# A change to a kernel

A Trainium2 kernel in Tile for eight cores. Each change is traced through the code before it is run; then its result is given, and at the end why.

## The inputs

From the reference program:

~~~python
D_MODEL = 2048
BATCH = 1
SEQ = 256
DEPTH = 1
N_META = 16
LN_EPS = 1e-5
ALPHA = (2 * DEPTH) ** 0.25
BETA = (8 * DEPTH) ** -0.25
POOL_WINDOWS = (2, 4, 8, 16)
N_POOL_GROUPS = len(POOL_WINDOWS)
POOL_GROUP_DIM = D_MODEL // 8
POOL_WIDTH = N_POOL_GROUPS * POOL_GROUP_DIM
SSD_HEAD_DIM = 64
SSD_WIDTH = 3 * D_MODEL // 2
SSD_HEADS = SSD_WIDTH // SSD_HEAD_DIM
SSD_GROUPS = 8
SSD_STATE = 128
CONV_K = 4
CHUNK = 128
DT_MIN = 0.001
DT_MAX = 0.1
CONV_DIM = SSD_WIDTH + 2 * SSD_GROUPS * SSD_STATE
MIX_WIDTH = POOL_WIDTH + SSD_WIDTH
IN_WIDTH = POOL_WIDTH + SSD_WIDTH + CONV_DIM + SSD_HEADS
PEER_HEADS = 8
PEER_NKEYS = 128
PEER_EXPERTS = PEER_NKEYS * PEER_NKEYS
PEER_TOPK = 16
PEER_QDIM = 256
PEER_BLOCK = 256
kernel_name = "hymba_pool_ssd_peer_deepnorm"
_first_inputs = setup_float32
_narrow_inputs = setup_float32
~~~

The reference program's inputs, by name, type and shape, before any split over the cores:

~~~text
x: bfloat16 [1, 256, 2048]
meta_tokens: bfloat16 [16, 2048]
ln_in_g: bfloat16 [2048]
ln_in_b: bfloat16 [2048]
w_in: bfloat16 [1, 2048, 9264]
pool_w: bfloat16 [1, 4, 256, 256]
pool_scale: bfloat16 [1, 1024]
conv_w: bfloat16 [1, 4, 5120]
conv_b: bfloat16 [1, 5120]
dt_bias: bfloat16 [1, 48]
A_log: bfloat16 [1, 48]
D_skip: bfloat16 [1, 48]
ssd_norm_g: bfloat16 [1, 3072]
w_out: bfloat16 [1, 4096, 2048]
ln1_g: bfloat16 [1, 2048]
ln1_b: bfloat16 [1, 2048]
peer_wq: bfloat16 [1, 2048, 2048]
peer_keys: bfloat16 [1, 2, 128, 128]
peer_u: bfloat16 [1, 16384, 2048]
peer_v: bfloat16 [1, 16384, 2048]
ln2_g: bfloat16 [1, 2048]
ln2_b: bfloat16 [1, 2048]
~~~

## The kernel

This version passes the check below.

~~~python
import math
import concourse.bass as bass
import concourse.tile as tile
from concourse import mybir
BF = mybir.dt.bfloat16
F32 = mybir.dt.float32
U32 = mybir.dt.uint32
AF = mybir.ActivationFunctionType
ALU = mybir.AluOpType
AX = mybir.AxisListType
D = 2048
ALPHA = 2.0 ** 0.25
EPS = 1e-5
G8 = [list(range(8))]
def input_shard_spec():
    A = ("core_a", "core_b", "hbm")
    return {
        "x": (None, A, None),
        "pool_w": (None, ("core_a", "core_b"), None, "hbm"),
        "pool_scale": (None, A),
        "dt_bias": (None, A),
        "A_log": (None, A),
        "D_skip": (None, A),
        "ssd_norm_g": (None, A),
        "peer_wq": (None, None, A),
        "peer_u": (None, A, None),
        "peer_v": (None, A, None),
    }
def kernel(tc, ins, outs):
    nc = tc.nc
    out = outs[0]
    V, S, T, P, SP = nc.vector, nc.scalar, nc.tensor, nc.gpsimd, nc.sync
    sb = tc.sbuf_pool(name="sb", bufs=1)
    ps = tc.psum_pool(name="ps", bufs=1)
    with sb as sb, ps as ps, tc.manual_schedule(engines={mybir.EngineType.PE}):
        _body(tc, nc, ins, out, V, S, T, P, SP, sb, ps)
def _body(tc, nc, ins, out, V, S, T, P, SP, sb, ps):
    def st(shape, dt, name, tag=None, bufs=None):
        kw = {}
        if tag is not None:
            kw["tag"] = tag
        if bufs is not None:
            kw["bufs"] = bufs
        return cur_pool[0].tile(shape, dt, name=name, **kw)
    cur_pool = [sb]
    early = tc.sbuf_pool(name="early", bufs=1)
    ep = early.__enter__()
    def ea(shape, dt, name, tag=None, bufs=None):
        cur_pool[0] = ep
        t = st(shape, dt, name, tag, bufs)
        cur_pool[0] = sb
        return t
    def pt(shape, dt, name, tag, bufs):
        return ps.tile(shape, dt, name=name, tag=tag, bufs=bufs)
    def po(name, shape=(128, 512), dt=F32):
        return pt(list(shape), dt, name, "o", 4)
    def ptr(name, shape=(128, 1024), dt=BF):
        return pt(list(shape), dt, name, "t", 2)
    def psm(name, shape=(128, 512), dt=F32):
        return pt(list(shape), dt, name, "s", 2)
    bulk = []
    def after(dma, ins):
        tc.add_manual_dep(
            dma.ins, ins.ins.name,
            mybir.DependencyInfo(mybir.DependencyClass.Sync, mybir.DependencyReason.DATA),
            reason="load order",
        )
        return dma
    def gated(dma, depth=4):
        if len(bulk) >= depth:
            after(dma, bulk[-depth])
        bulk.append(dma)
        return dma
    x3 = ea([128, 3, 256], BF, "x3")
    for c in range(2):
        (SP, S)[c].dma_start(out=x3[:, c, :], in_=ins["x"][0].rearrange("(c i) (q f) -> c q i f", c=2, q=8)[c])
    def rows(src):
        return src.rearrange("(q o f) -> q o f", o=1, q=8).to_broadcast([8, 16, 256])
    gin = st([128, 2, 256], BF, "gin")
    for i, nm in enumerate(("ln_in_g", "ln_in_b")):
        SP.dma_start(out=gin[:, i, :], in_=rows(ins[nm][:]))
    pid_v = V.partition_id()
    pair = (T.partition_id() // 2) * 2
    grp = pid_v // 2
    lag = 14 - grp * 2 - (grp // 2) * 2 - (grp // 3) * 6
    w_in = ins["w_in"][0].rearrange("(k p) c -> p k c", p=128)
    wBC = st([128, 2, 16, 128], BF, "wBC", tag="e")
    u_in = ins["peer_u"][0]
    usp = [st([128, 2, 2048], BF, f"us{g}", tag=f"uv{g}") for g in range(8)]
    PE_G = (1, 3, 4)
    wdt = ea([128, 16, 6], BF, "wdt")
    wxh = [st([128, 8, 384], BF, f"wx{i}", tag=f"ut{1 + i}") for i in range(2)]
    wzh = [st([128, 8, 384], BF, f"wz{i}", tag=f"ut{3 + i}") for i in range(2)]
    wpp = st([128, 16, 256], BF, "wp", tag="ut5")
    wp = wpp[:, 0:8, :].rearrange("p a b -> p (a b)").rearrange("p (k c) -> p k c", k=16)
    pall = wpp[:, 8:16, :]
    wo2 = [st([128, 2, 2048], BF, f"wo{i}", tag=f"ut{6 + i}") for i in range(2)]
    wo = [wo2[i // 2][:, i % 2, :] for i in range(4)]
    def load_u(g, wrap=lambda d: d):
        rows_ = u_in[g * 256:(g + 1) * 256, :]
        if g in PE_G:
            for s_ in range(2):
                for hq in range(2):
                    wrap(SP.dma_start(out=usp[g][:, s_, hq * 1024:(hq + 1) * 1024].rearrange("e (b f) -> e b f", b=4),
                                      in_=rows_[s_ * 128:(s_ + 1) * 128].rearrange("e (b h f) -> h e b f", b=4, h=2)[hq]))
        else:
            for b in range(4):
                wrap(SP.dma_start(out=usp[g][32 * b:32 * b + 32].rearrange("j s (g d) -> j (s g) d", g=4),
                                  in_=rows_[:, b * 512:(b + 1) * 512].rearrange("(g j) d -> j g d", j=32)))
    SP.dma_start(out=x3[:, 2, :], in_=ins["meta_tokens"][:, :].rearrange("i (q f) -> q i f", q=8))
    load_u(0)
    pid = SP.partition_id()
    SP.dma_start(out=wdt[:], in_=w_in[:, :, bass.ds(pid * 6 + 9216, 6)])
    PR = ea([34, 128], BF, "PR")
    V.memset(PR[:], 0.0)
    cw = ins["conv_w"][0]
    cb = ins["conv_b"][0]
    for i, nm in enumerate(("dt_bias", "A_log")):
        P.dma_start(out=PR[32 + i:33 + i, 0:64].rearrange("o (q r) -> o q r", q=2)[:, :, 0:6],
                    in_=ins[nm][0].rearrange("(o q h) -> o q h", o=1, q=1).to_broadcast([1, 2, 6]))
    P.dma_start(out=PR[20:23, :], in_=ins["ssd_norm_g"][0].rearrange("(m c) -> m c", m=3))
    P.dma_start(out=PR[23:24, :], in_=ins["pool_scale"][:, :])
    P.dma_start(
        out=PR[24:27, :].rearrange("m (h c) -> m h c", h=2),
        in_=ins["D_skip"][0].rearrange("(m h o) -> m h o", m=3, h=2).to_broadcast([3, 2, 64]),
    )
    def params():
        pid_s = S.partition_id()
        S.dma_start(out=PR[0:12, :], in_=cw[:, bass.ds(pid_s * 384, 384)].rearrange("k (m c) -> k m c", m=3))
        S.dma_start(out=PR[27:30, :], in_=cb[bass.ds(pid_s * 384, 384)].rearrange("(m c) -> m c", m=3))
        S.dma_start(out=PR[12:20, :], in_=cw[:, 3072:5120].rearrange("k (i q c) -> k i q c", i=2, q=8)
                    [:, :, bass.ds(pid_s, 1), :].rearrange("k i o c -> k i (o c)"))
        S.dma_start(out=PR[30:32, :], in_=cb[3072:5120].rearrange("(i q c) -> i q c", i=2, q=8)
                    [:, bass.ds(pid_s, 1), :].rearrange("i o c -> i (o c)"))
    pw = ea([128, 2, 128], BF, "pw")
    keys = st([128, 2, 128], BF, "keys")
    w_out = ins["w_out"][0]
    v_in = ins["peer_v"][0]
    ident = st([128, 128], BF, "ident")
    P.memset(ident[:], 0.0)
    P.affine_select(out=ident[:], in_=ident[:], compare_op=ALU.not_equal, fill=1.0, base=0,
                    pattern=[[-1, 128]], channel_multiplier=1)
    sel16 = st([128, 16], F32, "sel16")
    V.tensor_reduce(sel16[:], ident[:].rearrange("p (a b) -> p b a", b=16), axis=AX.X, op=ALU.add)
    bones = st([128, 128], F32, "bones")
    bones_i = V.tensor_scalar(bones[:].rearrange("p (a b) -> p a b", b=16), sel16[:].unsqueeze(1).to_broadcast([128, 8, 16]),
                    1.0 / D, None, op0=ALU.mult)
    gbox = [st([128, 8, 256], BF, f"gbox{i}", tag="part", bufs=2) for i in range(2)]
    wdt2 = gbox[1][:, 4:8].rearrange("p a b -> p (a b)").rearrange("p (k c) -> p k c", k=16)
    V.memset(wdt2, 0.0)
    one2 = ea([1, 2], F32, "one2")
    V.memset(one2[:], 1.0)
    nhalf = st([128, 2], F32, "nhalf")
    V.memset(nhalf[:], -0.5)
    warm = ea([1, 2], F32, "warm")
    S.activation(warm[:], one2[:], AF.Exp)
    hT = st([128, 18, 16, 16], BF, "hT", tag="hT")
    V.memset(hT[:, 0], 0.0)
    negm = ea([128, 128], BF, "negm")
    onesq32 = ea([128, 1], F32, "onesq32")
    V.memset(onesq32[:], 1.0)
    onesq = ea([128, 1], BF, "onesq")
    V.memset(onesq[:], 1.0)
    ones64 = ea([64, 1], F32, "ones64")
    V.memset(ones64[:], 1.0)
    ebase = st([128, 16], F32, "ebase")
    V.memset(ebase[:], math.e)
    def ln_sums(srcs, nm):
        C = len(srcs)
        sums = st([128, C, 2], F32, "sums" + nm)
        junk = st([128, 256], BF, "junk" + nm, tag="junk")
        for c, s in enumerate(srcs):
            if c == 0:
                V.tensor_reduce(sums[:, c, 0:1], s, axis=AX.X, op=ALU.add)
                V.scalar_tensor_tensor(out=junk[:], in0=s, scalar=1.0, in1=s, op0=ALU.mult, op1=ALU.mult,
                                       accum_out=sums[:, c, 1:2])
            else:
                junk2 = st([128, 256], BF, "junk2" + nm, tag="junk2")
                V.tensor_reduce(sums[:, c, 0:1], s, axis=AX.X, op=ALU.add)
                sum_s = S.activation(junk2[:], s, AF.Square, accum_out=sums[:, c, 1:2])
        return sums[:], (sum_s if C > 1 else None)
    def ln_scale(sums, C, nm):
        p = psm("ps_st" + nm)
        T.matmul(p[:, 0:2 * C], bones[:], sums.rearrange("p c t -> p (c t)"), start=True, stop=True)
        mu = st([128, C, 2], F32, "mu" + nm)
        pv = p[:, 0:2 * C].rearrange("p (c t) -> p c t", t=2)
        V.tensor_copy(mu[:, :, 0], pv[:, :, 0])
        V.tensor_scalar(mu[:, :, 1], pv[:, :, 1], EPS, None, op0=ALU.add)
        rs = st([128, C], F32, "rs" + nm)
        for c in range(C):
            b = V.scalar_tensor_tensor(out=rs[:, c:c + 1], in0=mu[:, c, 0:1], scalar=mu[:, c, 0:1],
                                       in1=mu[:, c, 1:2], op0=ALU.mult, op1=ALU.subtract, reverse1=True)
            P.tensor_tensor(rs[:, c:c + 1], rs[:, c:c + 1], nhalf[:, 0:1], op=ALU.pow)
        return mu[:, :, 0], rs, b
    def ln_center(src, mu, gb, tmp, b):
        with tc.issue_after(b.ins):
            V.scalar_tensor_tensor(out=tmp, in0=src, scalar=mu, in1=gb[:, 0, :], op0=ALU.subtract, op1=ALU.mult)
    def ln_out(tmp, rs, gb, dst):
        return V.scalar_tensor_tensor(out=dst, in0=tmp, scalar=rs, in1=gb[:, 1, :], op0=ALU.mult, op1=ALU.add)
    def tok_to_T(src, dst, nm, eng="V"):
        p = pt([128, 256], BF, "ps_T" + nm, "s", 2)
        for j in range(2):
            T.transpose(p[:, j * 128:(j + 1) * 128], src[:, j * 128:(j + 1) * 128], ident[:])
        cp = S.copy if eng == "S" else V.tensor_copy
        return cp(dst.rearrange("c (q j) i -> c j q i", j=2), p[:, 0:256].rearrange("c (j q i) -> c j q i", j=2, q=8))
    uT2 = [st([128, 16, 256], BF, f"uT{g}", tag=f"ut{g}") for g in range(8)]
    todo = [(2 * g + s_, hf) for g in PE_G for s_ in range(2) for hf in range(2)]
    def ufill(pat, tag="t"):
        for e in pat[:len(todo)]:
            a, hf = todo.pop(0)
            p = pt([128, 1024], BF, f"ps_ut{a}{hf}", tag, 2 if tag == "t" else 4)
            cols = usp[a // 2][:, a % 2, hf * 1024:(hf + 1) * 1024].rearrange("e (p r) -> e r p", r=8)
            for j in range(8):
                T.transpose(p[:, j * 128:(j + 1) * 128], cols[:, j], ident[:])
            dst = uT2[a // 2][:, hf * 8:hf * 8 + 8, (a % 2) * 128:(a % 2 + 1) * 128]
            src = p[:].rearrange("p (j e) -> p j e", j=8)
            if e == "S":
                S.copy(dst, src)
            else:
                V.tensor_copy(dst, src)
    def udve(a):
        g, s_ = a // 2, a % 2
        src = usp[g][:, s_, :].bitcast(F32).rearrange("p (g h i c) -> p h g c i", g=4, h=2, i=32)
        dst = uT2[g][:].rearrange("p k e -> p (k e)").bitcast(F32).rearrange(
            "p (h c s g j) -> p s h g c j", h=2, c=4, s=2, g=4)[:, s_]
        for h in range(2):
            V.transpose(dst[:, h], src[:, h])
    def ukey(g, kk, s_):
        if g in PE_G:
            return uT2[g][:, kk, s_ * 128:(s_ + 1) * 128]
        v = uT2[g][:].rearrange("p k e -> p (k e)").rearrange("p (c e t) -> p c t e", c=8, t=2)
        return v[:, kk // 2, kk % 2, s_ * 128:(s_ + 1) * 128]
    def bcast(dst, src, pat, stream=None, ns=3000, **kw):
        with tc.collective(replica_groups=G8, shared_outs=[dst], sems=1, stream=stream) as cc:
            (r,) = cc.sems
            n = cc.remote_dma_broadcast_einops(dst, src, remote_sem=r, **pat, **kw)
            cc.wait_inc(r, n, acquire=[dst], expected_ns=ns)
    def allgather(dst, src, pat, **kw):
        bcast(dst, src, {"repeat": pat}, **kw)
    def alltoall(dst, src, pat, **kw):
        bcast(dst, src, {"rearrange": pat}, **kw)
    with tc.issue_after(bones_i.ins):
        sm0, sum_s = ln_sums([x3[:, 0], x3[:, 1]], "0")
    with tc.issue_after(sum_s.ins):
        params()
    mu0, rs0, b0 = ln_scale(sm0, 2, "0")
    tmp0 = st([128, 2, 256], F32, "tmp0", tag="tmpf")
    hb = st([128, 2, 256], BF, "hb")
    mine0 = st([128, 2, 16, 16], BF, "mine0", tag="mine", bufs=1)
    for c in range(2):
        ln_center(x3[:, c], mu0[:, c:c + 1], gin, tmp0[:, c], b0)
    tmpm = ea([128, 256], F32, "tmpm", tag="yf", bufs=2)
    for c in range(2):
        ln_out(tmp0[:, c], rs0[:, c:c + 1], gin, hb[:, c])
    hTt = hT[:, 2:18].rearrange("p (r c) k i -> p c r k i", c=2)
    for c in range(2):
        last = tok_to_T(hb[:, c], mine0[:, c], f"0{c}")
        allgather(hTt[:, c], mine0[:, c], "R p k i -> S p R k i", stream=c)
    rest = tc.issue_after(last.ins)
    rest.__enter__()
    V.tensor_copy(wdt2[:, :, 0:6], wdt[:])
    V.tensor_copy(wdt2[:, :, 32:38], wdt[:])
    smm, _ = ln_sums([x3[:, 2]], "m")
    mum, rsm, bm = ln_scale(smm, 1, "m")
    hm = ea([128, 256], BF, "hm")
    ln_center(x3[:, 2], mum[:, 0:1], gin, tmpm[:], bm)
    hml = ln_out(tmpm[:], rsm[:, 0:1], gin, hm[:])
    with tc.issue_after(hml.ins):
        for a in range(2):
            udve(a)
    h_own = st([128, 2, 256], F32, "h_own", tag="res")
    for c in range(2):
        V.scalar_tensor_tensor(out=h_own[:, c], in0=tmp0[:, c], scalar=rs0[:, c:c + 1], in1=gin[:, 1, :],
                               op0=ALU.mult, op1=ALU.add)
    for h in range(2):
        after(gated(SP.dma_start(out=wxh[h][:], in_=w_in[:, h * 8:h * 8 + 8, bass.ds(pid * 384 + 4096, 384)])), last)
    for i in range(2):
        gated(SP.dma_start(out=wBC[:, i], in_=w_in[:, :, bass.ds(pid * 128 + (7168 + 1024 * i), 128)]))
    gated(SP.dma_start(out=wp, in_=w_in[:, :, bass.ds(pid * 128, 128)]))
    load_u(1, gated)
    for h in range(2):
        gated(SP.dma_start(out=wzh[h][:], in_=w_in[:, h * 8:h * 8 + 8, bass.ds(pid * 384 + 1024, 384)]))
    gated(SP.dma_start(out=pw[:], in_=ins["pool_w"][0, 0].rearrange("(k p) d -> p k d", p=128)))
    g1 = st([128, 2, 256], BF, "g1")
    g2 = st([128, 2, 256], BF, "g2")
    for t, a, b in ((g1, "ln1_g", "ln1_b"), (g2, "ln2_g", "ln2_b")):
        for i, nm in enumerate((a, b)):
            gated(SP.dma_start(out=t[:, i, :], in_=rows(ins[nm][0])))
    load_u(2, gated)
    gated(SP.dma_start(out=wo[0], in_=w_out[bass.ds(pid * 128, 128), :]))
    for i in range(3):
        gated(SP.dma_start(out=wo[1 + i], in_=w_out[bass.ds(pid * 384 + (1024 + 128 * i), 128), :]))
    gated(SP.dma_start(out=keys[:], in_=ins["peer_keys"][0].rearrange("i k c -> k i c")))
    load_u(3, gated)
    P.memset(negm[:], 0.0)
    P.affine_select(out=negm[:], in_=negm[:], compare_op=ALU.is_ge, fill=-30000.0, base=0,
                    pattern=[[1, 128]], channel_multiplier=-1)
    coef = ea([128, 8, 4], F32, "coef")
    for g in range(4):
        for j in range(4):
            val = 0.5 ** (g + 1) if j == 3 else float(g > j)
            P.memset(coef[:, 2 * g:2 * g + 2, j], val)
    iot_i = st([128, 128], mybir.dt.int32, "iot_i")
    P.iota(iot_i[:], pattern=[[1, 128]], base=0, channel_multiplier=0)
    iot_f = st([128, 16], F32, "iot_f")
    iot_b = st([128, 128], BF, "iot_b")
    V.tensor_copy(iot_b[:], iot_i[:])
    V.tensor_copy(iot_f[:], iot_i[:, 0:16])
    cf = ea([128, 1, 4], F32, "cf")
    V.tensor_copy(cf[:], coef[:, bass.ds(pid_v, 1), :])
    selm = ea([128, 8], BF, "selm")
    cs3 = ea([128, 272], BF, "cs3")
    V.memset(cs3[64:128, :], 0.0)
    nselm = ea([128, 8], BF, "nselm")
    V.tensor_tensor(selm[:], ident[:, 0:8], ident[:, 32:40], op=ALU.add)
    V.tensor_scalar(nselm[:], selm[:], -1.0, None, op0=ALU.mult)
    rest.__exit__(None, None, None)
    def proj(pview, w_of_k, lo):
        for k in range(16):
            T.matmul(pview, w_of_k(k), hT[:, lo:18, k, :], start=(k == 0), stop=(k == 15))
    pdt = po("ps_dt")
    pdv = pdt[0:64, 0:288].rearrange("c (r t) -> c r t", r=18)
    for par in range(2):
        lo, n = (2, 8) if par == 0 else (1, 9)
        if par == 1:
            tok_to_T(hm[:], hT[:, 1], "m", "S")
            pp = ptr("ps_PR")
            T.transpose(pp[:, 0:34], PR[:], ident[0:34, 0:34])
        for k in range(16):
            T.matmul(pdv[:, lo:lo + 2 * n - 1:2, :], wdt2[:, k, :], hT[:, lo:lo + 2 * n - 1:2, k, :],
                     start=(k == 0), stop=(k == 15))
    PC = ea([128, 34], F32, "PC")
    V.tensor_copy(PC[:], pp[:, 0:34])
    PH = ea([128, 32], F32, "PH")
    V.tensor_scalar(PH[:], pp[:, 0:32], 0.5, None, op0=ALU.mult)
    bc_f = PC[0:64, 32:34]
    S.activation(bc_f[:, 1:2], bc_f[:, 1:2], AF.Exp)
    V.tensor_scalar(bc_f[:, 1:2], bc_f[:, 1:2], -1.0, None, op0=ALU.mult)
    ubox = ea([128, 5, 288], BF, "ubox")
    V.memset(ubox[:, :, 0:16], 0.0)
    u_sb = [ubox[:, m] for m in range(5)]
    ngh = PH[:, 20:23]
    pscl = PC[:, 23:24]
    Dc = PC[:, 24:27]
    ab = ea([64, 272], F32, "ab")
    S.activation(ab[:], pdt[0:64, 16:288], AF.Abs, bias=bc_f[:, 0:1])
    S.activation(ab[:], ab[:], AF.Exp, scale=-1.0)
    S.activation(ab[:], ab[:], AF.Ln, bias=1.0)
    dt = ea([64, 272], F32, "dt")
    V.tensor_scalar(dt[:], pdt[0:64, 16:288], bc_f[:, 0:1], 0.0, op0=ALU.add, op1=ALU.max)
    V.tensor_tensor(dt[:], dt[:], ab[:], op=ALU.add)
    ad = ab
    V.tensor_scalar(ad[:], dt[:], bc_f[:, 1:2], None, op0=ALU.mult)
    cs = ea([64, 272], F32, "cs")
    V.tensor_tensor_scan(cs[:], ones64[:].to_broadcast([64, 272]), ad[:], 0.0, op0=ALU.mult, op1=ALU.add)
    V.tensor_copy(cs3[0:64, :], cs[:])
    V.tensor_tensor(cs3[32:64, :], cs[32:64, :], cs3[32:64, :], op=ALU.subtract)
    dtb = ea([32, 272], BF, "dtb")
    V.tensor_copy(dtb[:], dt[0:32, :])
    xc = [ea([128, 272], BF, f"xc{m}") for m in range(5)]
    wsel = [lambda k, m=m: wxh[k // 8][:, k % 8, m * 128:(m + 1) * 128] for m in range(3)]
    wsel += [lambda k: wBC[:, 0, k, :], lambda k: wBC[:, 1, k, :]]
    def inproj(m, p):
        S.copy(u_sb[m][:, 16:288], p[:, 0:272])
        acc = ea([128, 272], F32, f"acc{m}", tag="acc", bufs=2)
        cols = [(k * 3 + m) if m < 3 else 12 + k * 2 + (m - 3) for k in range(4)]
        S.activation(acc[:], p[:, 0:272], AF.Identity, scale=PH[:, cols[3]:cols[3] + 1], bias=PH[:, 27 + m:28 + m])
        for k in range(3):
            V.scalar_tensor_tensor(out=acc[:], in0=u_sb[m][:, 13 + k:285 + k], scalar=PH[:, cols[k]:cols[k] + 1],
                                   in1=acc[:], op0=ALU.mult, op1=ALU.add)
        th = ea([128, 272], BF, f"th{m}", tag="th", bufs=2)
        S.activation(th[:], acc[:], AF.Tanh)
        V.scalar_tensor_tensor(out=xc[m][:], in0=th[:], scalar=1.0, in1=acc[:], op0=ALU.add, op1=ALU.mult)
    pus = [po(f"ps_u{m}") for m in range(3)]
    for h in range(2):
        for m in range(3):
            for k in range(8 * h, 8 * h + 8):
                T.matmul(pus[m][:, 0:272].rearrange("c (r t) -> c r t", r=17), wsel[m](k), hT[:, 1:18, k, :],
                         start=(k == 0), stop=(k == 15))
    for m in range(3):
        inproj(m, pus[m])
    for m in range(3, 5):
        p = po(f"ps_u{m}")
        proj(p[:, 0:272].rearrange("c (r t) -> c r t", r=17), wsel[m], 1)
        inproj(m, p)
    blocks = ((0, 128), (128, 128), (256, 16))
    pd = ptr("ps_dtT")
    for i, (o, n) in enumerate(blocks):
        T.transpose(pd[0:n, i * 32:(i + 1) * 32], dtb[:, o:o + n], ident[0:32, 0:32])
    dtc = ea([128, 3, 6], F32, "dtc")
    V.tensor_copy(dtc[:, 0:2, :], pd[:, 0:64].rearrange("p (b h) -> p b h", b=2)[:, :, 0:6])
    V.tensor_copy(dtc[0:16, 2, :], pd[0:16, 64:70])
    pn = psm("ps_ncs")
    for i, (o, n) in enumerate(blocks):
        T.matmul(pn[0:n, i * 8:i * 8 + 8], cs3[:, o:o + n], nselm[:], start=True, stop=True)
    ncs = ea([128, 3, 8], F32, "ncs")
    V.tensor_copy(ncs[:, 0:2, :].rearrange("p a b -> p (a b)"), pn[:, 0:16])
    V.tensor_copy(ncs[0:16, 2, :], pn[0:16, 16:24])
    Bt, Ct = xc[3], xc[4]
    CB = ea([128, 400], BF, "CB")
    CBc = ea([16, 16], BF, "CBc")
    def cb():
        pcb = po("ps_cb")
        T.matmul(pcb[:, 0:256], Bt[:, 0:128], Ct[:, 16:272], start=True, stop=True)
        T.matmul(pcb[:, 256:400], Bt[:, 128:256], Ct[:, 128:272], start=True, stop=True)
        T.matmul(pcb[0:16, 400:416], Bt[:, 256:272], Ct[:, 256:272], start=True, stop=True)
        V.tensor_copy(CB[:], pcb[:, 0:400])
        V.tensor_copy(CBc[:], pcb[0:16, 400:416])
    hbox = st([128, 4096], BF, "hbox", tag="h1T")
    Mh = hbox[:, 0:2400].rearrange("p (h l) -> p h l", h=6)
    Mc = ea([128, 6, 16], BF, "Mc")
    def decay(h):
        lsel = selm[:, h:h + 1].to_broadcast([128, 128])
        p = po(f"ps_m{h}")
        T.matmul(p[:, 0:256], lsel, cs3[:, 16:272], start=True, stop=False)
        T.matmul(p[:, 0:112], ident[:], negm[:, 16:128], start=False, stop=True)
        T.matmul(p[:, 256:400], lsel, cs3[:, 128:272], start=True, stop=False)
        T.matmul(p[:, 256:384], ident[:], negm[:], start=False, stop=True)
        T.matmul(p[:, 400:416], lsel, cs3[:, 256:272], start=True, stop=False)
        T.matmul(p[:, 400:416], ident[:], negm[:, 0:16], start=False, stop=True)
        q = p[0:16, 400:416]
        S.activation(Mh[:, h, 0:256], p[:, 0:256], AF.Exp, bias=ncs[:, 0, h:h + 1])
        S.activation(Mh[:, h, 256:400], p[:, 256:400], AF.Exp, bias=ncs[:, 1, h:h + 1])
        S.activation(Mc[0:16, h, :], q, AF.Exp, bias=ncs[0:16, 2, h:h + 1])
    def decay_cb(h):
        V.tensor_tensor(Mh[:, h, :], Mh[:, h, :], CB[:], op=ALU.mult)
        return V.tensor_tensor(Mc[0:16, h, :], Mc[0:16, h, :], CBc[:], op=ALU.mult)
    pbox = st([128, 2, 288], F32, "pbox", tag="wq")
    plt_ = ea([128, 256], BF, "pl")
    mix0 = ea([128, 256], BF, "mix0")
    def pool_in():
        p = po("ps_p")
        proj(p[:, 0:272].rearrange("c (r t) -> c r t", r=17), lambda k: wp[:, k, :], 1)
        sums = pbox[:, 0, 0:272]
        V.tensor_tensor_scan(sums, onesq32[:].to_broadcast([128, 272]), p[:, 0:272], 0.0, op0=ALU.mult, op1=ALU.add)
        diff = pbox[:, 1, 0:256]
        V.tensor_tensor(diff, sums[:, 16:272], pbox[:, 0, bass.ds(lag, 256)], op=ALU.subtract)
        V.scalar_tensor_tensor(out=plt_[:], in0=diff, scalar=cf[:, 0, 3:4], in1=p[:, 16:272],
                               op0=ALU.mult, op1=ALU.subtract)
        allgather(pall, plt_[:], "R p t -> S p R t", stream=2)
    yg = [gbox[0][:, m] for m in range(3)]
    ysq = [gbox[0][:, 3 + m] for m in range(3)]
    thz = [gbox[0][:, 6 + m % 2] for m in range(3)]
    gz = [gbox[1][:, m] for m in range(3)]
    yf = [ea([128, 256], F32, f"yf{m}", tag="yf", bufs=2) for m in range(3)]
    ygn = [ea([128, 256], BF, f"ygn{m}") for m in range(3)]
    def z_in(m):
        p = po(f"ps_z{m}")
        proj(p[:, 0:256].rearrange("c (r t) -> c r t", r=16),
             lambda k: wzh[k // 8][:, k % 8, m * 128:(m + 1) * 128], 2)
        S.activation(thz[m], p[:, 0:256], AF.Tanh, scale=0.5)
        V.scalar_tensor_tensor(out=gz[m], in0=thz[m], scalar=1.0, in1=p[:, 0:256], op0=ALU.add, op1=ALU.mult)
    X = hbox[:, 2400:3552].rearrange("p (i h c) -> p i h c", i=3, h=6)
    P.memset(Mc[:], 0.0)
    P.memset(X[:, 2], 0.0)
    def xt(i):
        o, n = blocks[i]
        p = ptr(f"ps_x{i}")
        for m in range(3):
            T.transpose(p[0:n, m * 128:(m + 1) * 128], xc[m][:, o:o + n], ident[:])
        V.tensor_tensor(X[0:n, i], p[0:n, 0:384].rearrange("p (h c) -> p h c", h=6),
                        dtc[0:n, i, :].unsqueeze(2).to_broadcast([n, 6, 64]), op=ALU.mult)
    def yout(m):
        p = po(f"ps_y{m}")
        for i in range(2):
            h = 2 * m + i
            o = p[64 * i:64 * i + 64, :]
            T.matmul(o[:, 0:256], X[:, 0, h, :], Mh[:, h, 0:256], start=True, stop=False)
            T.matmul(o[:, 112:256], X[:, 1, h, :], Mh[:, h, 256:400], start=False, stop=False)
            T.matmul(o[:, 240:256], X[:, 2, h, :], Mc[:, h, :], start=False, stop=True)
        V.scalar_tensor_tensor(out=yf[m][:], in0=xc[m][:, 16:272], scalar=Dc[:, m:m + 1], in1=p[:, 0:256],
                               op0=ALU.mult, op1=ALU.add)
    def cri(ap):
        return ap.rearrange("p (c r i) -> p r c i", c=2, r=8)
    def rci(ap):
        return ap.rearrange("p (r c i) -> p r c i", c=2, r=8)
    def gate(m):
        V.tensor_tensor(yg[m], yf[m][:], gz[m], op=ALU.mult)
        S.activation(cri(ysq[m]), rci(yg[m]), AF.Square)
        return V.tensor_scalar(cri(ygn[m][:]), rci(yg[m]), ngh[:, m:m + 1], None, op0=ALU.mult)
    mix = [mix0] + ygn
    e1 = st([128, 2, 8, 256], BF, "e1", tag="e")
    def tsel(t, c):
        return t[:, c * 128:(c + 1) * 128]
    def pool_mix():
        p = po("ps_pm")
        for j in range(2):
            T.matmul(p[:, 0:256], pw[:, j, :], pall[:, bass.ds(pair + j, 1), :], start=(j == 0), stop=(j == 1))
        S.activation(cri(mix0[:]), rci(p[:, 0:256]), AF.Copy, scale=pscl)
    def dec(h):
        decay(h)
        return decay_cb(h)
    pool_in()
    decay(0)
    decay(1)
    ufill("S")
    decay(2)
    decay(3)
    cb()
    decay_cb(0)
    decay_cb(1)
    decay_cb(2)
    decay_cb(3)
    ufill("S")
    z_in(0)
    xt(0)
    xt(1)
    dec(4)
    xt(2)
    d5 = dec(5)
    z_in(1)
    yout(0)
    g0 = gate(0)
    with tc.issue_after(g0.ins):
        udve(4)
    pool_mix()
    z_in(2)
    yout(1)
    gate(1)
    yout(2)
    gg = gate(2)
    wq = st([128, 16, 256], BF, "wq", tag="wq")
    for hq in range(2):
        wql = gated(SP.dma_start(out=wq[:, hq * 8:hq * 8 + 8, :].rearrange("p r c -> p (r c)"),
                           in_=ins["peer_wq"][0].rearrange("(b h i r) c -> h b i (r c)", b=4, h=2, i=32)[hq]))
    load_u(4, lambda d: gated(d, depth=2))
    pp0 = st([128, 2, 4, 512], BF, "pp0", tag="h1T")
    for c in range(2):
        for db in range(4):
            p = po(f"ps_op{c}{db}")
            T.matmul(p[:, :], tsel(mix[0], c), wo[0][:, db * 512:(db + 1) * 512], start=True, stop=True)
            S.copy(pp0[:, c, db, :], p[:, :])
        if c == 0:
            ufill("VV")
    pr = psm("ps_rms")
    for c in range(2):
        for m in range(3):
            T.matmul(pr[:, c:c + 1], ysq[m][:, c * 128:(c + 1) * 128], onesq[:], start=(m == 0), stop=(m == 2))
    rms = ea([128, 2], F32, "rms")
    rmi = V.tensor_scalar(rms[:], pr[:, 0:2], 1.0 / 1536.0, EPS, op0=ALU.mult, op1=ALU.add)
    P.tensor_tensor(rms[:], rms[:], nhalf[:], op=ALU.pow)
    with tc.issue_after(rmi.ins):
        udve(5)
    def outproj(c):
        part = st([128, 4, 512], BF, f"part{c}", tag="part", bufs=2)
        for db in range(4):
            p = po(f"ps_o{c}{db}")
            for kc in range(1, 4):
                T.matmul(p[:, :], tsel(mix[kc], c), wo[kc][:, db * 512:(db + 1) * 512], start=(kc == 1), stop=(kc == 3))
            pev = V.scalar_tensor_tensor(out=part[:, db, :], in0=p[:, :], scalar=rms[:, c:c + 1], in1=pp0[:, c, db, :],
                                   op0=ALU.mult, op1=ALU.add)
        alltoall(e1[:, c], part[:].rearrange("p a (b f) -> p (a b) f", f=256), "R (S i) q f -> S (q i) R f",
                 sizes={"S": 8, "q": 8}, stream=c)
        return pev
    outproj(0)
    pev = outproj(1)
    early.__exit__(None, None, None)
    late = tc.sbuf_pool(name="late", bufs=1, reuse_waits="tile")
    lp = late.__enter__()
    def la(shape, dt, name, tag=None, bufs=None):
        cur_pool[0] = lp
        t = st(shape, dt, name, tag, bufs)
        cur_pool[0] = sb
        return t
    def fold(e, nm):
        p = psm("ps_f" + nm)
        for r in range(8):
            T.matmul(p[:, 0:256], ident[:], e[:, r, :], start=(r == 0), stop=(r == 7))
        return p
    rr = st([128, 2, 256], F32, "rr")
    mine1 = st([128, 2, 256], BF, "mine1", tag="mine", bufs=1)
    h1T = st([128, 16, 256], BF, "h1T", tag="h1T")
    h1k = h1T[:].rearrange("p r (c h i t) -> p h c t r i", c=4, h=2, i=16)
    tmp1 = st([128, 2, 256], F32, "tmp1", tag="tmpf")
    mr1 = {}
    sums1 = st([128, 2, 2], F32, "sums1")
    sums2 = st([128, 2, 2], F32, "sums2")
    def rsum(dst, res, add, sums):
        junk = st([128, 256], BF, "junkr", tag="junk")
        r = V.scalar_tensor_tensor(out=dst, in0=res, scalar=ALPHA, in1=add, op0=ALU.mult, op1=ALU.add, accum_out=sums[:, 0:1])
        V.scalar_tensor_tensor(out=junk[:], in0=dst, scalar=1.0, in1=dst, op0=ALU.mult, op1=ALU.mult,
                               accum_out=sums[:, 1:2])
        return r
    def ln1_head(c):
        p = fold(e1[:, c], f"1{c}")
        return rsum(rr[:, c], h_own[:, c], p[:, 0:256], sums1[:, c])
    def ln1_mid(c):
        mu, rs, b = ln_scale(sums1[:, c:c + 1], 1, f"1{c}")
        mr1[c] = (mu, rs)
        ln_center(rr[:, c], mu[:, 0:1], g1, tmp1[:, c], b)
        ln_out(tmp1[:, c], rs[:, 0:1], g1, hb[:, c])
    def ln1_tail(c):
        m = V.transpose(mine1[:, c].bitcast(F32).rearrange("p (c i) -> p c i", c=4),
                    hb[:, c].bitcast(F32).rearrange("p (i c) -> p c i", c=4))
        allgather(h1T[:, c * 8:c * 8 + 8], mine1[:, c], "R p k -> S p R k", stream=c)
        return m
    h1f = st([128, 2, 256], F32, "h1f", tag="res")
    ufill("SV", "o")
    rr0 = ln1_head(0)
    ufill("SS", "o")
    ln1_mid(0)
    ufill("S", "o")
    ln1_head(1)
    ufill("S", "o")
    for g in (5, 6, 7):
        load_u(g, lambda d: gated(after(d, rr0), depth=2))
    ln1_tail(0)
    ufill("S", "o")
    ln1_mid(1)
    ufill("S", "o")
    m1 = ln1_tail(1)
    with tc.issue_after(m1.ins):
        udve(10)
        udve(11)
    keysT = st([128, 2, 128], BF, "keysT")
    pk = ptr("ps_k")
    for i in range(2):
        T.transpose(pk[:, i * 128:(i + 1) * 128], keys[:, i, :], ident[:])
    S.copy(keysT[:].rearrange("p a b -> p (a b)"), pk[:, 0:256])
    qT = la([128, 2, 256], BF, "qT")
    Gr2 = st([128, 2, 8, 16, 16], BF, "Gr2", tag="hT")
    Gr = [Gr2[:, c] for c in range(2)]
    def query(c):
        p = po(f"ps_q{c}")
        for i in range(2):
            for k in range(16):
                T.matmul(p[:, i * 128:(i + 1) * 128].rearrange("c (r t) -> c r t", r=8), wq[:, k, i * 128:(i + 1) * 128],
                         h1k[:, k // 8, (k // 2) % 4, k % 2, c * 8:c * 8 + 8, :], start=(k == 0), stop=(k == 15))
        return S.copy(qT[:, :, c * 128:(c + 1) * 128], p[:, 0:256].rearrange("p (i t) -> p i t", i=2))
    pk3s = {}
    def topk(c):
        sc = psm(f"ps_s{c}")
        for i in range(2):
            T.matmul(sc[:, i * 128:(i + 1) * 128], tsel_q(qT, i, c), keysT[:, i, :], start=True, stop=True)
        s_sb = la([128, 2, 128], F32, f"s_sb{c}")
        S.copy(s_sb[:].rearrange("p a b -> p (a b)"), sc[:, 0:256])
        v16 = la([128, 2, 16], F32, f"v16{c}")
        i16 = la([128, 2, 16], U32, f"i16{c}")
        wk = la([128, 2, 128], F32, f"wk{c}", tag="wk")
        for i in range(2):
            V.max(v16[:, i, 0:8], s_sb[:, i, :])
            V.max_index(i16[:, i, 0:8], v16[:, i, 0:8], s_sb[:, i, :])
            V.match_replace(wk[:, i, :], v16[:, i, 0:8], s_sb[:, i, :], -3.0e38)
            V.max(v16[:, i, 8:16], wk[:, i, :])
            V.max_index(i16[:, i, 8:16], v16[:, i, 8:16], wk[:, i, :])
        cand = la([128, 16, 16], F32, f"cand{c}", tag="cand")
        V.tensor_tensor(cand[:], v16[:, 0, :].unsqueeze(2).to_broadcast([128, 16, 16]),
                        v16[:, 1, :].unsqueeze(1).to_broadcast([128, 16, 16]), op=ALU.add)
        cflat = cand[:].rearrange("p a b -> p (a b)")
        ct = la([128, 16], F32, f"ct{c}")
        ci = la([128, 16], U32, f"ci{c}")
        cw2 = la([128, 256], F32, f"cw2{c}", tag="cw2")
        V.max(ct[:, 0:8], cflat)
        V.max_index(ci[:, 0:8], ct[:, 0:8], cflat)
        V.match_replace(cw2[:], ct[:, 0:8], cflat, -3.0e38)
        V.max(ct[:, 8:16], cw2[:])
        V.max_index(ci[:, 8:16], ct[:, 8:16], cw2[:])
        abi = la([128, 2, 16], U32, f"abi{c}")
        V.tensor_scalar(abi[:, 0, :], ci[:], 4, None, op0=ALU.logical_shift_right)
        ab2 = V.tensor_scalar(abi[:, 1, :], ci[:], 15, None, op0=ALU.bitwise_and)
        abf = la([128, 2, 16], F32, f"abf{c}")
        V.tensor_copy(abf[:], abi[:])
        ixf = la([128, 2, 16], F32, f"ixf{c}")
        V.tensor_copy(ixf[:], i16[:])
        pk3 = la([128, 3, 16], BF, f"pk3{c}")
        for i in range(2):
            eq = la([128, 16, 16], F32, f"eq{c}{i}", tag="eq", bufs=2)
            V.tensor_tensor(eq[:], abf[:, i, :].unsqueeze(2).to_broadcast([128, 16, 16]),
                            iot_f[:].unsqueeze(1).to_broadcast([128, 16, 16]), op=ALU.is_equal)
            V.tensor_tensor(eq[:], eq[:], ixf[:, i, :].unsqueeze(1).to_broadcast([128, 16, 16]), op=ALU.mult)
            with nc.allow_low_precision(reason="one nonzero integer below 128 per sum: exact in bf16"):
                V.tensor_reduce(pk3[:, i, :], eq[:], axis=AX.X, op=ALU.add)
        dl = la([128, 16], F32, f"dl{c}")
        V.tensor_scalar(dl[:], ct[:], ct[:, 0:1], None, op0=ALU.subtract)
        with tc.issue_after(ab2.ins):
            for a in (12 + 2 * c, 13 + 2 * c):
                udve(a)
        ex = la([128, 16], F32, f"ex{c}")
        P.tensor_tensor(ex[:], ebase[:], dl[:], op=ALU.pow)
        sm = la([128, 1], F32, f"sm{c}")
        V.tensor_reduce(sm[:], ex[:], axis=AX.X, op=ALU.add)
        V.reciprocal(sm[:], sm[:])
        pklast = V.tensor_scalar(pk3[:, 2, :], ex[:], sm[:], None, op0=ALU.mult)
        pk3s[c] = pk3
        return pklast
    rfs = {}
    def route(c):
        pT = ptr(f"ps_pk{c}")
        T.transpose(pT[0:48, 0:128], pk3s[c][:].rearrange("p a b -> p (a b)"), ident[:])
        sT = la([48, 128], BF, f"sT{c}")
        S.copy(sT[:], pT[0:48, 0:128])
        rv = la([128, 3, 16], BF, f"rv{c}")
        alltoall(rv[:], sT[:], "R (x k) (S i) -> S (R k) x i", sizes={"x": 3, "S": 8}, stream=c, ns=2500)
        rfs[c] = la([128, 3, 16], F32, f"rf{c}")
        V.tensor_copy(rfs[c][:], rv[:])
    Gss = [st([128, 128, 16], BF, f"Gs{c}", tag="part", bufs=2) for c in range(2)]
    def gbuild(c, g):
        rf = rfs[c]
        pg = pt([128, 512], F32, f"ps_g{c}{g}", "t", 2)
        for i4 in range(4):
            i = g * 4 + i4
            o1 = la([128, 128], BF, f"o1_{c}{i}", tag="o1", bufs=10)
            o2 = la([128, 128], BF, f"o2_{c}{i}", tag="o2", bufs=10)
            V.tensor_scalar(o2[:], iot_b[:], rf[:, 1, i:i + 1], None, op0=ALU.is_equal)
            V.tensor_scalar(o1[:], iot_b[:], rf[:, 0, i:i + 1], rf[:, 2, i:i + 1], op0=ALU.is_equal, op1=ALU.mult)
            T.matmul(pg[:, i4 * 128:(i4 + 1) * 128], o2[:], o1[:], start=True, stop=True)
        S.copy(Gss[c][:, :, g * 4:g * 4 + 4].rearrange("p a t -> p t a"), pg[:].rearrange("p (t a) -> p t a", t=4))
    def gsend(c):
        alltoall(Gr[c], Gss[c][:], "R p (S a) t -> S p R a t", sizes={"S": 8}, stream=c)
    actT = st([128, 16, 2, 128], BF, "actT", tag="wq")
    def act(a2):
        p = po(f"ps_a{a2}")
        for s_ in range(2):
            for k in range(16):
                T.matmul(p[:, s_ * 256:(s_ + 1) * 256].rearrange("c (r t) -> c r t", r=16),
                         ukey(a2, k, s_), h1k[:, k // 8, (k // 2) % 4, k % 2], start=(k == 0), stop=(k == 15))
        return S.activation(actT[:, a2 * 2:a2 * 2 + 2].rearrange("p a c t -> p (a c t)"), p[:], AF.Gelu)
    query(0)
    tk0 = topk(0)
    qlast = query(1)
    act(0)
    with tc.issue_after(tk0.ins):
        tk1 = topk(1)
    for c in range(2):
        V.scalar_tensor_tensor(out=h1f[:, c], in0=tmp1[:, c], scalar=mr1[c][1][:, 0:1], in1=g1[:, 1, :],
                               op0=ALU.mult, op1=ALU.add)
    vt = []
    vpair = [st([128, 2, 2048], BF, f"v{g}", tag=f"uv{g}") for g in range(8)]
    for a in range(16):
        d = gated(SP.dma_start(out=vpair[a // 2][:, a % 2, :], in_=v_in[a * 128:(a + 1) * 128, :]), depth=2)
        vt.append(vpair[a // 2][:, a % 2, :])
    act(1)
    act(2)
    route(0)
    act(3)
    act(4)
    route(1)
    gbuild(0, 0)
    gbuild(0, 1)
    act(5)
    gbuild(0, 2)
    gbuild(0, 3)
    gsend(0)
    act(6)
    gbuild(1, 0)
    gbuild(1, 1)
    act(7)
    gbuild(1, 2)
    gbuild(1, 3)
    gsend(1)
    assert not todo
    e2 = st([128, 2, 8, 256], BF, "e2", tag="e")
    oall = st([128, 2, 8, 256], BF, "oall", tag="h1T")
    def gmul(c):
        for a4 in range(4):
            sl = slice(a4 * 4, a4 * 4 + 4)
            av = actT[:, sl, c, :].rearrange("p a (r i) -> p a r i", r=8)
            V.tensor_tensor(av, av, Gr[c][:, :, sl, :].rearrange("p r a i -> p a r i"), op=ALU.mult)
    def values(c):
        part = st([128, 4, 512], BF, f"vpart{c}", tag="part", bufs=2)
        pq = part[:].rearrange("p a (b f) -> p (a b) f", f=256)
        def block(nm, db, o, n, eng):
            p = po(f"ps_v{c}{db}{nm}")
            for a in range(16):
                T.matmul(p[:, 0:n], actT[:, a, c, :], vt[a][:, db * 512 + o:db * 512 + o + n],
                         start=(a == 0), stop=(a == 15))
            (S.copy if eng == "S" else V.tensor_copy)(part[:, db, o:o + n], p[:, 0:n])
        def send(lo, n):
            alltoall(e2[lo * 16:(lo + n) * 16, c], pq[:, lo:lo + n], "R (S i) q f -> S (q i) R f",
                     sizes={"S": 8, "q": n}, stream=c)
        block("", 0, 0, 512, "S")
        if c == 1:
            ln2_head(0)
        block("", 1, 0, 512, "V")
        if c == 1:
            send(0, 4)
        block("", 2, 0, 512, "S")
        if c == 1:
            ln2_tail(0)
        if c == 0:
            block("", 3, 0, 512, "V")
            send(0, 8)
        else:
            block("a", 3, 0, 256, "S")
            block("b", 3, 256, 256, "V")
            send(4, 4)
    tmp2 = st([128, 2, 256], F32, "tmp2", tag="tmpf")
    def ln2_head(c):
        if c == 0:
            f4 = la([128, 4, 256], F32, "f4")
            V.tensor_tensor(f4[:], e2[:, 0, 0:4, :], e2[:, 0, 4:8, :], op=ALU.add)
            V.tensor_tensor(f4[:, 0:2], f4[:, 0:2], f4[:, 2:4], op=ALU.add)
            V.tensor_tensor(f4[:, 0], f4[:, 0], f4[:, 1], op=ALU.add)
            s = f4[:, 0]
        else:
            s = fold(e2[:, c], f"2{c}")[:, 0:256]
        rsum(rr[:, c], h1f[:, c], s, sums2[:, c])
    def ln2_tail(c):
        mu, rs, b = ln_scale(sums2[:, c:c + 1], 1, f"2{c}")
        ln_center(rr[:, c], mu[:, 0:1], g2, tmp2[:, c], b)
        ln_out(tmp2[:, c], rs[:, 0:1], g2, hb[:, c])
        ov = out[0].rearrange("(r c i) d -> c r i d", r=8, c=2)[c]
        for h in range(2):
            allgather(oall[:, c, 4 * h:4 * h + 4], hb[h * 64:h * 64 + 64, c], "R (q i) f -> S (R i) q f",
                      sizes={"q": 4}, stream=(c, "out", h))
            (SP, S)[h].dma_start(out=ov[:, :, h * 1024:h * 1024 + 1024],
                                 in_=oall[:, c, 4 * h:4 * h + 4].rearrange("p q f -> p (q f)"))
    gmul(0)
    values(0)
    gmul(1)
    values(1)
    ln2_head(1)
    ln2_tail(1)
    late.__exit__(None, None, None)
def tsel_q(qT, i, c):
    return qT[:, i, c * 128:(c + 1) * 128]
~~~

## The check

Each version is built for the chip and then run in the instruction-level simulator with its race detector on. The run must end, and the outputs must be finite and agree with the reference within bounds. A version can fail by a data race, a semaphore race, a deadlock, NaN or inf, wrong values, a read of memory that it has not written, or a refusal by the build. The simulator fills memory that was never written with NaN and refuses most reads of bytes that still belong to an earlier tile. Tile gives a tile its slot at its first write; tiles of one tag take their slots in the order in which the code first writes them, while other ready work may be reordered; a deadlock over slots is found when the kernel is built. The race detector takes semaphore waits and drains, with what follows from them, as order. Queue order serves between TensorE's matmuls and transposes, except in the row-tile case below; on another engine it does not order a compute instruction's write after an earlier compute instruction's read, whatever the distance. It also counts as data races, when nothing orders them, two engines on one PSUM bank and 32-partition quadrant, reads included; two matmuls from different row tiles of one tiling mode into one bank and quadrant; and two Pool instructions in which different Q7 cores both read or both write the same 16 partitions, the cores being counted from each operand's start partition. A wait on an engine's compute instruction covers its earlier compute instructions. Most reads of SBUF or PSUM bytes last written under another tensor's name are refused, padding included.

## Change 1, to the kernel above

~~~diff
--- before.py
+++ after.py
@@ -73,9 +73,13 @@
         return dma
     x3 = ea([128, 3, 256], BF, "x3")
     for c in range(2):
-        (SP, S)[c].dma_start(out=x3[:, c, :], in_=ins["x"][0].rearrange("(c i) (q f) -> c q i f", c=2, q=8)[c])
+        S.dma_start(out=x3[:, c, :], in_=ins["x"][0].rearrange("(c i) (q f) -> c q i f", c=2, q=8)[c])
     def rows(src):
         return src.rearrange("(q o f) -> q o f", o=1, q=8).to_broadcast([8, 16, 256])
+    pid = SP.partition_id()
+    w_in = ins["w_in"][0].rearrange("(k p) c -> p k c", p=128)
+    wdt = ea([128, 16, 6], BF, "wdt")
+    SP.dma_start(out=wdt[:], in_=w_in[:, :, bass.ds(pid * 6 + 9216, 6)])
     gin = st([128, 2, 256], BF, "gin")
     for i, nm in enumerate(("ln_in_g", "ln_in_b")):
         SP.dma_start(out=gin[:, i, :], in_=rows(ins[nm][:]))
@@ -83,12 +87,10 @@
     pair = (T.partition_id() // 2) * 2
     grp = pid_v // 2
     lag = 14 - grp * 2 - (grp // 2) * 2 - (grp // 3) * 6
-    w_in = ins["w_in"][0].rearrange("(k p) c -> p k c", p=128)
     wBC = st([128, 2, 16, 128], BF, "wBC", tag="e")
     u_in = ins["peer_u"][0]
     usp = [st([128, 2, 2048], BF, f"us{g}", tag=f"uv{g}") for g in range(8)]
     PE_G = (1, 3, 4)
-    wdt = ea([128, 16, 6], BF, "wdt")
     wxh = [st([128, 8, 384], BF, f"wx{i}", tag=f"ut{1 + i}") for i in range(2)]
     wzh = [st([128, 8, 384], BF, f"wz{i}", tag=f"ut{3 + i}") for i in range(2)]
     wpp = st([128, 16, 256], BF, "wp", tag="ut5")
@@ -108,9 +110,7 @@
                 wrap(SP.dma_start(out=usp[g][32 * b:32 * b + 32].rearrange("j s (g d) -> j (s g) d", g=4),
                                   in_=rows_[:, b * 512:(b + 1) * 512].rearrange("(g j) d -> j g d", j=32)))
     SP.dma_start(out=x3[:, 2, :], in_=ins["meta_tokens"][:, :].rearrange("i (q f) -> q i f", q=8))
-    load_u(0)
-    pid = SP.partition_id()
-    SP.dma_start(out=wdt[:], in_=w_in[:, :, bass.ds(pid * 6 + 9216, 6)])
+    SP.dma_start(out=wxh[0][:], in_=w_in[:, 0:8, bass.ds(pid * 384 + 4096, 384)])
     PR = ea([34, 128], BF, "PR")
     V.memset(PR[:], 0.0)
     cw = ins["conv_w"][0]
@@ -170,7 +170,7 @@
         sums = st([128, C, 2], F32, "sums" + nm)
         junk = st([128, 256], BF, "junk" + nm, tag="junk")
         for c, s in enumerate(srcs):
-            if c == 0:
+            if C == 1:
                 V.tensor_reduce(sums[:, c, 0:1], s, axis=AX.X, op=ALU.add)
                 V.scalar_tensor_tensor(out=junk[:], in0=s, scalar=1.0, in1=s, op0=ALU.mult, op1=ALU.mult,
                                        accum_out=sums[:, c, 1:2])
@@ -243,15 +243,15 @@
         sm0, sum_s = ln_sums([x3[:, 0], x3[:, 1]], "0")
     with tc.issue_after(sum_s.ins):
         params()
-    mu0, rs0, b0 = ln_scale(sm0, 2, "0")
+    ms0 = [ln_scale(sm0[:, c:c + 1], 1, f"0{c}") for c in range(2)]
     tmp0 = st([128, 2, 256], F32, "tmp0", tag="tmpf")
     hb = st([128, 2, 256], BF, "hb")
     mine0 = st([128, 2, 16, 16], BF, "mine0", tag="mine", bufs=1)
     for c in range(2):
-        ln_center(x3[:, c], mu0[:, c:c + 1], gin, tmp0[:, c], b0)
+        ln_center(x3[:, c], ms0[c][0][:, 0:1], gin, tmp0[:, c], ms0[c][2])
     tmpm = ea([128, 256], F32, "tmpm", tag="yf", bufs=2)
     for c in range(2):
-        ln_out(tmp0[:, c], rs0[:, c:c + 1], gin, hb[:, c])
+        ln_out(tmp0[:, c], ms0[c][1][:, 0:1], gin, hb[:, c])
     hTt = hT[:, 2:18].rearrange("p (r c) k i -> p c r k i", c=2)
     for c in range(2):
         last = tok_to_T(hb[:, c], mine0[:, c], f"0{c}")
@@ -265,15 +265,12 @@
     hm = ea([128, 256], BF, "hm")
     ln_center(x3[:, 2], mum[:, 0:1], gin, tmpm[:], bm)
     hml = ln_out(tmpm[:], rsm[:, 0:1], gin, hm[:])
-    with tc.issue_after(hml.ins):
-        for a in range(2):
-            udve(a)
     h_own = st([128, 2, 256], F32, "h_own", tag="res")
     for c in range(2):
-        V.scalar_tensor_tensor(out=h_own[:, c], in0=tmp0[:, c], scalar=rs0[:, c:c + 1], in1=gin[:, 1, :],
+        V.scalar_tensor_tensor(out=h_own[:, c], in0=tmp0[:, c], scalar=ms0[c][1][:, 0:1], in1=gin[:, 1, :],
                                op0=ALU.mult, op1=ALU.add)
-    for h in range(2):
-        after(gated(SP.dma_start(out=wxh[h][:], in_=w_in[:, h * 8:h * 8 + 8, bass.ds(pid * 384 + 4096, 384)])), last)
+    after(gated(SP.dma_start(out=wxh[1][:], in_=w_in[:, 8:16, bass.ds(pid * 384 + 4096, 384)])), last)
+    load_u(0, lambda d: after(gated(d), last))
     for i in range(2):
         gated(SP.dma_start(out=wBC[:, i], in_=w_in[:, :, bass.ds(pid * 128 + (7168 + 1024 * i), 128)]))
     gated(SP.dma_start(out=wp, in_=w_in[:, :, bass.ds(pid * 128, 128)]))
@@ -356,7 +353,7 @@
     V.tensor_copy(cs3[0:64, :], cs[:])
     V.tensor_tensor(cs3[32:64, :], cs[32:64, :], cs3[32:64, :], op=ALU.subtract)
     dtb = ea([32, 272], BF, "dtb")
-    V.tensor_copy(dtb[:], dt[0:32, :])
+    dtl = V.tensor_copy(dtb[:], dt[0:32, :])
     xc = [ea([128, 272], BF, f"xc{m}") for m in range(5)]
     wsel = [lambda k, m=m: wxh[k // 8][:, k % 8, m * 128:(m + 1) * 128] for m in range(3)]
     wsel += [lambda k: wBC[:, 0, k, :], lambda k: wBC[:, 1, k, :]]
@@ -370,7 +367,7 @@
                                    in1=acc[:], op0=ALU.mult, op1=ALU.add)
         th = ea([128, 272], BF, f"th{m}", tag="th", bufs=2)
         S.activation(th[:], acc[:], AF.Tanh)
-        V.scalar_tensor_tensor(out=xc[m][:], in0=th[:], scalar=1.0, in1=acc[:], op0=ALU.add, op1=ALU.mult)
+        return V.scalar_tensor_tensor(out=xc[m][:], in0=th[:], scalar=1.0, in1=acc[:], op0=ALU.add, op1=ALU.mult)
     pus = [po(f"ps_u{m}") for m in range(3)]
     for h in range(2):
         for m in range(3):
@@ -382,7 +379,10 @@
     for m in range(3, 5):
         p = po(f"ps_u{m}")
         proj(p[:, 0:272].rearrange("c (r t) -> c r t", r=17), wsel[m], 1)
-        inproj(m, p)
+        xcl = inproj(m, p)
+    with tc.issue_after(xcl.ins):
+        for a in range(2):
+            udve(a)
     blocks = ((0, 128), (128, 128), (256, 16))
     pd = ptr("ps_dtT")
     for i, (o, n) in enumerate(blocks):
~~~

### Trace

1. The hunks, in order.
 - a: both x3 halves load from S. `pid`, `w_in`, `wdt` and the wdt load move ahead of `gin`.
 - b: the old definitions of `w_in` and `wdt` go.
 - c: `load_u(0)` and the old wdt load go. An ungated load of `wxh[0]` (tag ut1) takes their place.
 - d: in `ln_sums`, `c == 0` becomes `C == 1`. Touches `junk`, `junk2` and `sums`.
 - e: one `ln_scale` of width 2 becomes two of width 1 (tag "s", names ps_st00 and ps_st01); `ln_center` and `ln_out` follow.
 - f: `udve(0)` and `udve(1)` leave; `h_own` takes the new scales; `wxh[1]` and then `load_u(0)` are gated and wait on `last`.
 - g: `dtl` names an instruction.
 - h: `inproj` returns its last V instruction.
 - i: `udve(0)` and `udve(1)` come after `xcl`.

2. Hunks a and b. Are the names defined before use? The wdt load uses `w_in`, `pid` and `wdt`, all set in the three lines above it. `ea` and `cur_pool` exist already. `wdt` stays in pool `early` with shape [128,16,6], so no space changes. The columns are pid*6+9216, at most 7*6+9216+6 = 9264. IN_WIDTH is 1024+3072+5120+48 = 9264, so the last core ends exactly at the edge. Its readers are the two copies into `wdt2`, after the write under the same name. The x3 loads have the same shapes and merely issue from ACT, a legal DMA issuer. Chunk 2 of x3 is still written by SP from meta_tokens. Disjoint chunks, each with its own completion wait from Tile. Closed.

3. Hunk c. `wxh` is built before the new DMA line. The destination is [128,8,384]; the source is `w_in[:, 0:8, ds(pid*384+4096, 384)]`, the old loop's h=0 slice, since h*8:h*8+8 is 0:8. The new load of `wxh[1]` takes 8:16, the old h=1. Both halves are written once. Do the readers see them? `wsel[m](k)` reads `wxh[k // 8][:, k % 8, ...]`: k=0 reads half 0 slot 0, k=7 half 0 slot 7, k=15 half 1 slot 7. Does an early first write of wx0 disturb tag ut1? The next tile there is uT2[1], first written by `ufill` well after, and wx0 is still the first. Closed.

4. Hunk d, the branch. With C=2, c=0 and c=1 both take the else path: V reduces into sums[:, c, 0:1], S squares with accum_out into sums[:, c, 1:2]. All four columns are written before the matmuls. `sum_s` is bound on both trips and is returned when C > 1. With C=1 the V path runs and `(sum_s if C > 1 else None)` never evaluates the unbound name. `smm, _` discards None. Correct.

5. Hunk d, the scratch. `junk2` is now made twice under the name "junk20" in tag junk2, with one slot. Does the second write race the first? Both are S writes of a scratch that nobody reads; the second tile takes its slot after the release of the first, and Tile generates that wait. A repeated name also occurs for "junkr", made afresh by each `rsum`. Can the wait close a cycle? The first square needs only x3 chunk 0, and nothing it awaits depends on the second. No.
 `junk0` is now allocated and never written. A slot is given at first write, so it takes none, and "junkm" in the same one-slot tag has nothing to wait for. How the release of a tile without accessors is generated is not in the printed lines; a small residual doubt.

6. Hunk d, order. `params()` is queued after `sum_s`, now the second square on S. The squares need the x3 loads, issued from S earlier, and no parameter. PR's DMAs need the V memset of PR, which does not await `params`. `transpose(pp, PR)` comes much later. No cycle. ACT's Square writes bf16 scratch in SBUF and an fp32 accumulator, both in the form already used for c=1.

7. Hunk e, shapes. `sm0` is `sums[:]`, [128,2,2]; `sm0[:, c:c+1]` is [128,1,2], flattened to [128,2]. The matmul writes p[:, 0:2]; `pv` is [128,1,2]. `mu` is [128,1,2], and the returned `mu[:, :, 0]` is [128,1], so `[:, 0:1]` is a valid pointer scalar. `rs` is [128,1]. For c=1 the group reads sums columns 2 and 3, the right mean and square. The element chain is unchanged, so the values match: variance is sq+eps−mu², raised to −0.5 on Pool.
 Do old names survive? `mu0`, `rs0` and `b0` occurred in center, out and `h_own`; all are replaced by `ms0[c][...]`. The triple's index 2 is `b`, whose `.ins` `issue_after` takes. Good.

8. Hunk e, PSUM. Tag "s" holds two banks. First writes follow PE order: ps_st00, ps_st01, ps_T00, ps_T01, ps_stm, ps_Tm. ps_T00 needs ps_st00 released, which needs the two V reads into mu00. Those await only the first matmul. ps_T01 needs ps_st01's V reads, which do not await T01. ps_stm needs T00's V copy to mine0. Nothing cycles. Two live tiles do not share a bank, so the V reads of st00 while PE writes st01 fall in different banks. Could ln_center(0), queued after b(0), block b(1)? It needs only mu00, x3 and gin, so at most it delays. Each group uses start=True alone in its bank, so the has_written bits are cleared by its own matmul.

9. Hunk f, loads. Bulk is now wxh[1], four u0 DMAs, then wBC. The first four have no depth edge; the fourth u0 DMA waits on wxh[1]. `gated` returns the dma and `after` takes `.ins` of it, as in the later lambda with rr0. `last` is the V copy for c=1, which depends on x3, gin and PE, none of it on these loads. Group 0 is not in PE_G, so there are four DMAs, one per b, on 32-partition strips: all 128 partitions of usp[0] written. Nothing before `udve` reads usp[0]; `todo` covers groups 1, 3 and 4 only. Tag uv0's next tile, vpair[0], is first written after `act(0)`. Closed.

10. Hunks f and i. Who needs `udve(0)` and `udve(1)`? They write uT2[0] (tag ut0, no other tile), first read by `act(0)`, well below. Both halves s_=0 and s_=1 are still run. Is `xcl` bound? The loop over 3 and 4 leaves the m=4 result, a V instruction. It awaits the m=4 projection, which needs wBC and hT and, through PE's fixed order, wxh. wBC's loads sit behind gated DMAs by depth 4: wBC[0] waits on u0's first DMA, a load that waits on `last` only. No load waits on `udve`. So projection, `xcl`, `udve` is a chain without a return edge. The transposes are single-input, SBUF to SBUF, start partition 0, so no two-quadrant hazard arises.

11. Does the delay threaten PE's fixed order? PE next wants dtb transposes (V copy earlier), `ps_ncs`, the projection in `pool_in`, decay matmuls. The V copies that release tag "t" and "o" banks may queue behind four transposes, but those need only usp[0]. A delay, not a wait loop.

12. `dtl` is unused. The added `return` alters nothing in `inproj`. The first three calls discard it.

13. Weighing. No fault was found. The riskiest new access is the second ACT square into the one-slot `junk2` tag, with the unwritten `junk0` beside it; the release wait that Tile gives on slot reuse closes the first, and slot-at-first-write closes the second. The late `udve` pair is closed by `act(0)` being the first reader of uT2[0]. The forecast is a pass.

Verdict before the run: it passes the check (chance of passing: 90 in 100).

### Result

The version passed the check.

## Why change 1 passed

A near version read memory that it had not written, or went out of bounds:

~~~text
concourse.bass_interp.WorkerFailure: Worker process crashed during simulation: 1 (exit code 1), 2 (exit code 1), 8 (exit code 1)
Worker 1 raised RuntimeError: Attempt to read data for sbuf tensor us0_120 (id: 10) accessed memory that's uninitialized
(The other workers' errors are in this exception's `raised`, and on stderr.)
~~~

From that version to this one:

~~~diff
--- before.py
+++ after.py
@@ -266,7 +266,4 @@
     ln_center(x3[:, 2], mum[:, 0:1], gin, tmpm[:], bm)
     hml = ln_out(tmpm[:], rsm[:, 0:1], gin, hm[:])
-    with tc.issue_after(hml.ins):
-        for a in range(2):
-            udve(a)
     h_own = st([128, 2, 256], F32, "h_own", tag="res")
     for c in range(2):
@@ -274,5 +271,5 @@
                                op0=ALU.mult, op1=ALU.add)
     after(gated(SP.dma_start(out=wxh[1][:], in_=w_in[:, 8:16, bass.ds(pid * 384 + 4096, 384)])), last)
-    load_u(0, gated)
+    load_u(0, lambda d: after(gated(d), last))
     for i in range(2):
         gated(SP.dma_start(out=wBC[:, i], in_=w_in[:, :, bass.ds(pid * 128 + (7168 + 1024 * i), 128)]))
@@ -357,5 +354,5 @@
     V.tensor_tensor(cs3[32:64, :], cs[32:64, :], cs3[32:64, :], op=ALU.subtract)
     dtb = ea([32, 272], BF, "dtb")
-    V.tensor_copy(dtb[:], dt[0:32, :])
+    dtl = V.tensor_copy(dtb[:], dt[0:32, :])
     xc = [ea([128, 272], BF, f"xc{m}") for m in range(5)]
     wsel = [lambda k, m=m: wxh[k // 8][:, k % 8, m * 128:(m + 1) * 128] for m in range(3)]
@@ -371,5 +368,5 @@
         th = ea([128, 272], BF, f"th{m}", tag="th", bufs=2)
         S.activation(th[:], acc[:], AF.Tanh)
-        V.scalar_tensor_tensor(out=xc[m][:], in0=th[:], scalar=1.0, in1=acc[:], op0=ALU.add, op1=ALU.mult)
+        return V.scalar_tensor_tensor(out=xc[m][:], in0=th[:], scalar=1.0, in1=acc[:], op0=ALU.add, op1=ALU.mult)
     pus = [po(f"ps_u{m}") for m in range(3)]
     for h in range(2):
@@ -383,5 +380,8 @@
         p = po(f"ps_u{m}")
         proj(p[:, 0:272].rearrange("c (r t) -> c r t", r=17), wsel[m], 1)
-        inproj(m, p)
+        xcl = inproj(m, p)
+    with tc.issue_after(xcl.ins):
+        for a in range(2):
+            udve(a)
     blocks = ((0, 128), (128, 128), (256, 16))
     pd = ptr("ps_dtT")
~~~

The break in the near version was at `udve(0)` and `udve(1)`, the only readers of `usp[0]`, which read it through `src = usp[g][:, s_, :]`. The change moves `load_u(0)` from near the top of the body to below the place where those calls used to stand. In the near version the calls still stood after `hml`, above `load_u(0, gated)`. The transposes were thus written before any DMA had filled the tile, and no load preceded them that they could wait for. The message names `us0_120` as uninitialized. It names no instruction, but the only reads of that tile in the code are the transposes in `udve(0)` and `udve(1)`.

The passing version removes the early loop and calls `udve(a)` under `tc.issue_after(xcl.ins)`, below the load. Tile then sees write before read and makes the transposes wait for the four strip DMAs, which together fill all 128 partitions.

The deciding rule is that Tile derives a read's wait from writes traced above it; the message and the order of the printed lines agree with it. `issue_after` only orders the calls behind `xcl`; it fills nothing. `act(0)`, the first reader of `uT2[0]`, still comes later. In the original kernel `load_u(0)` stood far above the early calls, which protected the same lines.

On a chip. No chip run of this version is shown, and a pass in the simulator leaves that open.

The trace in hindsight. The forecast was right. Steps 9 and 10 hold the deciding facts: "all 128 partitions of usp[0] written", and the `udve` pair below that load. Neither says that the old place would have read `usp[0]` before its load, and step 13 names the `junk2` square as riskiest instead, so the real risk is closed only by implication.

Step 10 is false at "No load waits on `udve`": `vpair[0]` shares tag `uv0`, so its two loads wait until `udve(0)` and `udve(1)` have read `usp[0]`. They come after `act(0)` in the code, so no cycle follows.

The pass settles step 5's doubt, which rested on unprinted lines: the unwritten `junk0` tile does no harm in the build or the simulator.

To carry over. When a load is moved down in a Tile kernel, list every reader of its tile and check that each is still traced below the load, because an ordering edge to some other instruction does not replace the missing write.
